# A change to a kernel

A Trainium2 kernel in raw Bass. Each change is traced through the code before it is run; then its result is given, and at the end why.

## The inputs

From the reference program:

~~~python
D_MODEL = 1024
BATCH = 1
SEQ = 512
DEPTH = 2
DEC_BATCH = 8
DEC_SEQ = 4
PAST_LEN = 4096
PAGE_SIZE = 128
MIX_WIDTH = D_MODEL
H_GLA = 4
DV_GLA = (MIX_WIDTH // 2) // H_GLA
DK_GLA = DV_GLA // 2
GATE_RANK = 16
GATE_TEMP = 16.0
H_RET = 4
DK_RET = (MIX_WIDTH // 2) // H_RET
DV_RET = DK_RET
D_FF = ((8 * D_MODEL // 3 + 127) // 128) * 128
CHUNK = 64
ROPE_BASE = 10000.0
EPS = 1e-6
PROJ_SIZES = (H_GLA * DK_GLA, H_GLA * DK_GLA, H_GLA * DV_GLA, H_GLA * DV_GLA, GATE_RANK,
              H_RET * DK_RET, H_RET * DK_RET, H_RET * DV_RET, H_RET * DV_RET)
PROJ_COLS = sum(PROJ_SIZES)
kernel_name = "hymba_gla_retnet_macaron_step"
_drawn_inputs = setup_inputs
def setup_inputs(seed: int = 0) -> dict:
    key = jax.random.key(seed)
    ks = jax.random.split(key, 16)
    f = jnp.float32
    nrm = lambda k, shape, s: jax.random.normal(k, shape, f) * s
    return {
        "x_prompt": nrm(ks[0], (BATCH, SEQ, D_MODEL), 1.0),
        "x_sample": nrm(ks[1], (DEC_BATCH, DEC_SEQ, D_MODEL), 1.0),
        "state_gla": nrm(ks[2], (DEPTH, DEC_BATCH, H_GLA, DK_GLA, DV_GLA), 2.0),
        "state_ret": nrm(ks[3], (DEPTH, DEC_BATCH, H_RET, DK_RET, DV_RET), 2.0),
        "norm_g": 1.0 + nrm(ks[4], (DEPTH, 6, D_MODEL), 0.05),
        "w1_gu": nrm(ks[5], (DEPTH, D_MODEL, 2 * D_FF), D_MODEL ** -0.5),
        "w1_down": nrm(ks[6], (DEPTH, D_FF, D_MODEL), D_FF ** -0.5),
        "w2_gu": nrm(ks[7], (DEPTH, D_MODEL, 2 * D_FF), D_MODEL ** -0.5),
        "w2_down": nrm(ks[8], (DEPTH, D_FF, D_MODEL), D_FF ** -0.5),
        "w_in": nrm(ks[9], (DEPTH, D_MODEL, PROJ_COLS), D_MODEL ** -0.5),
        "w_a2": nrm(ks[10], (DEPTH, GATE_RANK, H_GLA * DK_GLA), GATE_RANK ** -0.5),
        "b_a": nrm(ks[11], (DEPTH, H_GLA * DK_GLA), 0.1),
        "gn_gla": 1.0 + nrm(ks[12], (DEPTH, H_GLA * DV_GLA), 0.05),
        "gn_ret": 1.0 + nrm(ks[13], (DEPTH, H_RET * DV_RET), 0.05),
        "w_out": nrm(ks[14], (DEPTH, MIX_WIDTH, D_MODEL), MIX_WIDTH ** -0.5),
    }
def setup_inputs(seed=0):
    import zlib
    import numpy as np
    out = dict(_drawn_inputs(seed))
    spreads = {}
    factors = {}
    for name, (base, spread) in spreads.items():
        noise = np.random.default_rng([zlib.crc32(name.encode()), seed]).standard_normal(out[name].shape)
        drawn = base * np.exp(spread * noise) if base else spread * noise
        out[name] = __import__('jax').numpy.asarray(drawn.astype(out[name].dtype))
    for name, factor in factors.items():
        out[name] = (out[name] * factor).astype(out[name].dtype)
    return out
~~~

## The kernel

This version passes the check below. Parts that the changes do not touch are left out, as marked.

~~~python
from contextlib import ExitStack
import concourse.bass as bass
from concourse import mybir
F32 = mybir.dt.float32
F32R = mybir.dt.float32r
U8 = mybir.dt.uint8
ALU = mybir.AluOpType
ACT = mybir.ActivationFunctionType
AX = mybir.AxisListType
P = 128
EPS = 1e-6
LN_EXP = "natural_log_exp_and_others"
# ... lines 13 to 16 left out
CH = 128
LEVELS = (64, 32, 16, 8, 4, 2, 1)
X_PARTS = 4
class Signal:
    def __init__(self, sem, per_layer):
        self.sem, self.per = sem, per_layer
    def at(self, l, i):
        return l * self.per + (i + 1)
def const_layout(HR, T, TS, NS):
    cols, at = {}, 0
# ... lines 27 to 32 left out
def trunk_kernel(nc, x_prompt, x_sample, state_gla, state_ret, norm_g, w1_gu, w1_down, w2_gu, w2_down,
                 w_in, w_a2, b_a, gn_gla, gn_ret, w_out, consts, masks,
                 y_prompt, y_sample, gla_p, ret_p, gla_s, ret_s, gammas):
    DEPTH, NS, HG, DKG, DV = state_gla.shape
    HR, DKR = state_ret.shape[2:4]
    TP, D = x_prompt.shape[1:]
    DS = x_sample.shape[1]
    TS = NS * DS
    T = TP + TS
    HALF = T // 2
    TA = 2 * CH
# ... lines 44 to 47 left out
    KF = FF // P
    GR = w_a2.shape[1]
    NCH = TP // CH
    HA = HG + HR
    QT = HG * DKG // P
    NN = norm_g.shape[1]
    DOWN_KT = [(KF + UNITS - 1 - u) // UNITS for u in range(UNITS)]
# ... lines 55 to 60 left out
    V_BA = V_RET + DEPTH * HR
# ... lines 62 to 91 left out
    S = NCH
    QUADS = P // TS
    KR, KG = HR * P, QT * P
    IN_ORDER = (1, 2, 3, 0) + tuple(range(4, NIN))
    IN_BANK = [6, 0, 2, 4] + [2 * (t % 2) for t in range(4, NIN)]
    IN_SLOT_STEPS = {23: ("turn", 0), 24: ("scores", 0), 25: ("out", 0), 26: ("turn", 1)}
    HALF_STEPS = {"out": ("squares", "root"), "scores": ("scores", "state")}
    TURN_BANKS = (7, 4, 5)
    WARM_UP, AHEAD_OF_6 = 7, 4
# ... lines 101 to 108 stand in the diff
        def sb(name, shape, dt=F32):
            return ctx.enter_context(nc.sbuf_tensor(name, shape, dt))
        def sem(name):
            return ctx.enter_context(nc.semaphore(name))
        def sig(name, per_layer):
            return Signal(sem(name), per_layer)
        def overlay(*tensors):
            out = []
            with ExitStack() as place:
                for name, shape, dt in tensors:
                    out.append(place.enter_context(nc.sbuf_tensor(name, shape, dt)))
# ... lines 120 to 127 left out
        acc = sb("acc", [P, T])
        sq = sb("sq", [P, 2, T])
# ... lines 130 to 138 left out
        ret_state, gla_state, v_gla_s, v_split, k_split = overlay(
# ... lines 140 to 150 left out
        (qk_a, b_cum, e_buf, k_lvl, _, q_dec, k_dec, v_t, g_t, q_r, k_r, a_gla, a_gla_s, a_ret_s,
         w_a2_sb) = overlay(
# ... lines 153 to 160 left out
            ("a_gla_s", [TS, 2, 2, TS], F32), ("a_ret_s", [TS, HR, TS], F32),
            ("w_a2_sb", [2 * GR, QT * P], F32))
        v_tok, k_tok, a_ret, s_ret, o_tok, rms, v_ret_s = overlay(
            ("v_tok", [P, 2, HA, P], F32),
            ("k_tok", [P, HR * P + QT * P], F32),
            ("a_ret", [P, HR, CH], F32),
            ("s_ret", [P, 2, HR, DV], F32),
            ("o_tok", [P, HA, P], F32), ("rms", [P, 2, HA], F32), ("v_ret_s", [TS, HR, P], F32))
        v_rows, = overlay(("v_rows", [P, 2, HA, P], F32R))
        _, y_out, o_lo, o_hi = overlay(("ahead_of_v_t", [P, 7 * QT * T + QT * HALF], F32), ("y_out", [P, KD, T], F32),
                                       ("o_lo", [P, HA, T], F32R), ("o_hi", [P, HA, T], F32R))
        assert KD == HA == 2 * HR
        _, x_sq = overlay(("ahead_of_g_t", [P, (7 * QT + HA) * T + QT * HALF], F32), ("x_sq", [P, KD, T], F32))
        _, q_lvl = overlay(("ahead_of_g_t2", [P, (7 * QT + HA) * T + QT * HALF], F32), ("q_lvl", [P, QT, HALF], F32))
        _, w_third = overlay(("ahead_of_a_gla", [P, (7 * QT + 2 * HA + 2 * HR) * T + QT * HALF], F32),
                             ("w_third", [P, UNIT_KT, 2, P], F32R))
# ... lines 177 to 185 stand in the diff
        ps_row = ps.rearrange("p b c -> p (b c)")
        def pair(i):
            at = 2 * i * 512 + 512 - TA
            return ps_row[:, at:at + T]
        def bank_part(bank, a):
            return ps[:, bank, 512 - TA:512] if a == 0 else ps[:, bank + 1, 0:T - TA]
        ROOM = 512 - (T - TA)
        STATS_PLACE = ((slice(0, TA), ps[:, 0, 0:TA]), (slice(TA, TA + ROOM), ps[:, 1, T - TA:512]),
                       (slice(TA + ROOM, T), ps[:, 3, T - TA:T - TA + T - TA - ROOM]))
# ... lines 195 to 197 left out
        ident, ones, eps = c("ident"), c("ones"), c("eps")
# ... lines 199 to 221 left out
        y_sq, y_read = sig("y_sq", 3 * KD + 4), sig("y_read", 3 * KD + 4)
        acc_step = sig("acc_step", 3 * (KD - 2))
        post_sum, post_log, post_ready = sig("post_sum", 3 * 2), sig("post_log", 3 * 2), sig("post_ready", 3 * 2)
        x_ready = sig("x_ready", 3 * 2 * KP)
        y_scaled = sig("y_scaled", 3 * 2 * KP)
        gate_scaled, up_scaled = sig("gate_scaled", 2 * KF), sig("up_scaled", 2 * KF)
        gate_silu, h_prod = sig("gate_silu", 2 * KF), sig("h_prod", 2 * KF)
        hh_ready, h_ready = sig("hh_ready", 2 * KF), sig("h_ready", 2 * KF)
        in_read = sig("in_read", NIN)
        z_ready, z_abs, z_min = sig("z_ready", 1), sig("z_abs", 1), sig("z_min", 1)
        z_exp, z_ln, log_gate, b_ready = sig("z_exp", 1), sig("z_ln", 1), sig("log_gate", 1), sig("b_ready", 1)
        swapped, rot_parts, rotated = sig("swapped", 2 * HR), sig("rot_parts", 2 * HR), sig("rotated", 2 * HR)
        silu_done = sig("silu_done", HA)
        diff_ready, exp_ready, prod_ready = sig("diff_ready", NL + 1), sig("exp_ready", NL + 2), sig("prod_ready", NL + 2)
        diag_prod = sig("diag_prod", 1)
# ... lines 237 to 248 stand in the diff
        v_high, v_low = sig("v_high", 2), sig("v_low", 2)
        v_masked, s_delta, s_updated = sig("v_masked", HA), sig("s_delta", HA), sig("s_updated", HA)
        states_stored, states_loaded = sem("states_stored"), sem("states_loaded")
        oh_ready, ol_ready = sig("oh_ready", 3 * HA), sig("ol_ready", 3 * HA)
        y_turned, y_copied, y_copied_dve = sem("y_turned"), sem("y_copied"), sem("y_copied_dve")
        stored = sem("stored")
        block = ctx.enter_context(nc.Block())
        def out_slot(h):
            return (h % 2, h // 2) if h < HG else ((h - HG) // 2, 2 + (h - HG) % 2)
        CONV = (slice(0, TA), slice(TA, TP), slice(TP, T))
        def head_gain(l, h):
            return vecs[:, bass.ds(l * HG + ((V_GLA if h < HG else V_RET - HG) + h), 1)]
        def wait(eng, signal, l, i):
            eng.wait_ge(signal.sem, signal.at(l, i))
# ... lines 263 to 284 left out
        def weight_place(u, half, k0, n, keep, own=None):
            if own is not None:
                return own[:, k0:k0 + n, 0, :], own[:, k0:k0 + n, 1, :]
            if keep:
                at = sum(DOWN_KT[:u]) + k0
# ... lines 290 to 301 left out
        def _(sp):
# ... lines 303 to 307 left out
            def unit(g, u, rows, kt):
                sp.wait_ge(split_ready[split_slot(u, 1)], 2 * g + (u // 2 + 1))
                sp.sem_inc(units_issued, 1)
                sp.dma_start(raw[:, u, 0:kt, :], rows.rearrange("(k p) m -> p k m", p=P)).then_inc(raw_ready[u], 16)
            def k_parts(g, w, l, cols, kts):
                k0 = 0
# ... lines 314 to 348 left out
            sp.dma_start(y_sample.rearrange("b t d -> (b t) d"), y_tok[0:TS, NCH, :]).then_inc(stored, 16)
            sp.wait_ge(stored, 4 * 16)
        @block.gpsimd
        def _(pool):
# ... lines 353 to 355 left out
            def group(g, kts, order=UNIT_ORDER, keep=(), own={}):
                for i, (u, half) in enumerate(order):
                    _, k0, n = half_units(kts[u])[half]
                    hi, lo = weight_place(u, half, k0, n, u in keep, own.get(u))
                    pool.wait_ge(hi_split, g * (2 * UNITS) + (i + 1))
                    pool.tensor_tensor(lo, raw[:, u, k0:k0 + n, :], hi.bitcast(F32), ALU.subtract)\
                        .then_inc(split_ready[split_slot(u, half)], 1)
            def spread_sample(l):
                wait(pool, in_read, l, NIN - 1)
                for n, src, dst in ((HA, v_t, v_spread), (HR, k_r, k_spread[:, 0:HR, :]), (QT, k_dec, k_spread[:, HR:HR + QT, :])):
# ... lines 366 to 388 stand in the diff
                    with pool.Fori(1, UP_GROUPS) as i:
                        group(l * GROUPS + UP[f] + i, FULL_KT)
                    with pool.Fori(0, DOWN_GROUPS - 1) as i:
                        group(l * GROUPS + DOWN[f] + i, DOWN_KT)
                    group(l * GROUPS + DOWN[f] + KD - 1, DOWN_KT, keep=HELD_UNITS)
                    if f == 0:
                        wait(pool, a_high, l, 0)
                        pool.tensor_tensor(a_w[:, :, GR:2 * GR], a_raw[:, :, :], a_w[:, :, 0:GR].bitcast(F32),
                                           ALU.subtract).then_inc(a_split.sem, 1)
                        group(l * GROUPS + WIN, FULL_KT, own=THIRD_OWN)
# ... lines 399 to 405 stand in the diff
        def _(pe):
            for s in range(SPLIT_SLOTS):
                pe.sem_inc(split_used[s], 1)
            def wait_split(g, u, half):
                pe.wait_ge(split_ready[split_slot(u, half)], 2 * g + (u // 2 + 3))
# ... lines 411 to 416 left out
            def unit(g, u, kt, hi, lo, k0, bank, first, last, before_k=None, halves=(0, 1)):
# ... lines 418 to 438 left out
            def first_three(l, q, g0):
                for a in range(2):
                    for half, k0, n in half_units(KD):
# ... lines 442 to 444 left out
                        for k in range(n):
                            if a == 0 and k0 + k == STATS_AT[q] and (l, q) in STATS_BEHIND:
                                post_stats(*STATS_BEHIND[l, q], 1)
                            wait(pe, xs_ready, l, (q * 2 + a) * KD + k0 + k)
# ... lines 449 to 462 left out
            def ffn(l, f):
                g0 = l * GROUPS + UP[f]
                if f == 1:
                    wait(pe, s_updated, l, HA - 1)
# ... lines 467 to 476 left out
                def down_tile(m, par, before_k=None):
                    k0 = 0
# ... lines 479 to 547 left out
            def level_scores(l, n):
# ... lines 549 to 552 left out
                if n >= 2:
                    wait(pe, scores_taken, l, n - 1 if LEVELS[n - 1] < DS else n - 2)
                for c_ in range(NCH):
                    for hh in range(QT):
                        at = (c_ * QT + hh) * (CH // 2)
                        for p in range(2):
                            rows = slice(p * DKG, (p + 1) * DKG)
# ... lines 560 to 562 left out
                if m < DS:
                    wait(pe, scores_taken, l, n - 1)
                    pe.sem_inc(sample_begun, 1)
                    for hh in range(QT):
                        for p in range(2):
                            rows = slice(p * DKG, (p + 1) * DKG)
# ... lines 569 to 571 left out
            def diagonal_scores(l, sample):
# ... lines 573 to 575 left out
                t0, t1, n = (TP, T, TS) if sample else (0, TP, P)
# ... lines 577 to 581 left out
            def turn(l, c_):
                t0, b0 = c_ * CH, BANK0[c_]
# ... lines 584 to 587 left out
                elif c_ == 1:
                    wait(pe, o_normed, l, 0)
# ... lines 590 to 592 left out
                else:
                    wait(pe, o_normed, l, c_ - 2)
                    wait(pe, o_gated, l, c_ - 3)
# ... lines 596 to 602 left out
            def turn_sample(l, part):
                b0 = BANK0[S]
                if part == 0:
                    wait(pe, rows_spread, l, 0)
                    wait(pe, o_normed, l, NCH - 2)
                else:
                    wait(pe, o_gated, l, NCH - 3)
# ... lines 610 to 614 left out
            def scores(l, c_):
                t0, n, b0 = c_ * CH, (TS if c_ == S else CH), BANK0[c_]
                if c_ == S:
                    b0 = BANK0[NCH - 1] + 1
                    wait(pe, state_ready, l, NCH - 1)
# ... lines 620 to 631 left out
                for h in range(HG):
                    q, p = h // 2, h % 2
                    at = (HR + q) * P + p * DKG
# ... lines 635 to 637 left out
            def out(l, c_, heads=range(HR)):
                t0, b0 = c_ * CH, BANK0[c_]
                if 0 in heads:
                    wait(pe, a_ret_ready, l, c_)
                    if c_:
                        wait(pe, state_ready, l, c_ - 1)
                        wait(pe, qd_ready, l, c_ - 1)
                for h in range(HG if 0 in heads else 0):
                    q, p = h // 2, h % 2
                    a, i = out_slot(h)
                    o = ps[:, b0 + 2 * a, i * DV:(i + 1) * DV]
                    pe.matmul(o, a_gla[:, p, c_, q, :], v_tok[:, c_ % 2, h, :], start=True, stop=(c_ == 0))
                    if c_:
                        pe.matmul(o, q_dec[:, q, t0:t0 + CH], s_gla[:, (c_ - 1) % 2, p, q, :], start=False, stop=True)
                for h in heads:
                    a, i = out_slot(HG + h)
                    o = ps[:, b0 + 2 * a, i * DV:(i + 1) * DV]
                    mm = pe.matmul(o, a_ret[:, h, :], v_tok[:, c_ % 2, HG + h, :], start=True, stop=(c_ == 0))
                    if c_:
                        mm = pe.matmul(o, q_r[:, h, t0:t0 + CH], s_ret[:, (c_ - 1) % 2, h, :], start=False, stop=True)
# ... lines 658 to 678 stand in the diff
                    wait(pe, q_masked, l, 0)
# ... lines 680 to 705 stand in the diff
                if i == 0:
                    wait(pe, k_low, l, 0)
                if i >= 2:
                    wait(pe, s_updated, l, i - 2)
                else:
                    wait(pe, o_gated, l, S - 1)
                tile = HR + h // 2 if h < HG else h - HG
                keys = k_split[:, tile * P:(tile + 1) * P]
                for a in range(2):
                    mm = pe.matmul(ps[:, 2 * (i % 2) + a, :], keys,
                                   v_by_batch(i)[:, a * NS // 2:(a + 1) * NS // 2, :], start=True, stop=True)
# ... lines 717 to 724 left out
            def mixing_tail(l):
# ... lines 726 to 733 left out
                back(l, 2)
                out(l, 3, range(2, HR))
                turn_sample(l, 1)
                scores(l, S)
                out_sample(l, (0, 1))
                back(l, 3)
                out_sample(l, (2, 3))
                for h in range(HG, HA):
                    out_sample(l, (h,))
            def first_out_pair(l):
                g = l * GROUPS + WOUT
                for half, k0, n in half_units(KD):
# ... lines 746 to 753 stand in the diff
                            products(w_hi[:, s, k, :], w_lo[:, s, k, :], o_hi, o_lo, k0 + k, 4 + 2 * j, k0 + k == 0,
                                     k0 + k == KD - 1, parts=(0,))
                for j in range(2):
                    for half, k0, n in half_units(KD):
                        s = split_slot(j, half)
                        for k in range(n):
                            wait(pe, ol_ready, l, 2 * HA + k0 + k)
                            mm = products(w_hi[:, s, k, :], w_lo[:, s, k, :], o_hi, o_lo, k0 + k, 4 + 2 * j, k0 + k == 0,
                                          k0 + k == KD - 1, parts=(1,))
# ... lines 763 to 772 left out
            def last_out_tiles(l):
# ... lines 774 to 777 left out
                def part(u, a, half):
                    _, k0, n = half_units(KD)[half]
# ... lines 780 to 802 left out
            pe.transpose(ps[:, 5, 0:NV], vec_rows[0:NV, :], ident[0:NV, 0:NV]).then_inc(vec_turned, 1)
# ... lines 804 to 860 left out
        def _(act):
# ... lines 862 to 865 left out
            def pre_square(l, q, j):
                act.activation(x_sq[:, 2 * j:2 * j + 2, :], x[:, 2 * j:2 * j + 2, :], ACT.Square).then_inc(xsq_ready.sem, 1)
            def root(dst, src, i, log_sig, ready_sig, l):
                act.activation(dst, src, ACT.Ln, bias=eps, scale=1.0 / D).then_inc(log_sig.sem, 1)
                wait(act, log_sig, l, i)
                act.activation(dst, dst, ACT.Exp, scale=-0.5).then_inc(ready_sig.sem, 1)
# ... lines 872 to 874 left out
            def split_high(g, u, kts, halves_of=(0, 1), keep=False, own=None):
                for half in halves_of:
                    if half == 0:
                        act.wait_ge(raw_ready[u], g * 16 + 16)
                    _, k0, n = half_units(kts[u])[half]
# ... lines 880 to 882 left out
                    act.activation(hi, raw[:, u, k0:k0 + n, :], ACT.Copy).then_inc(hi_split, 1)
# ... lines 884 to 890 left out
            def pre_norm(l, q, first=0):
# ... lines 892 to 922 left out
                act.activation(rstd_pre[:, :], rstd_pre[:, :], ACT.Exp, scale=-0.5).then_inc(pre_ready.sem, 1)
            def up_pair(l, f, i, next_kts, units=((0, 1), (2, 3))):
                for par in range(2):
                    at = l * gate_scaled.per + i * 2 + (f * KF + par + 1)
                    act.wait_ge(gate_scaled.sem, at)
                    act.activation(tmp[:, 0, :], tmp[:, 0, :], ACT.Silu).then_inc(gate_silu.sem, 1)
                    act.wait_ge(h_prod.sem, at)
# ... lines 930 to 959 left out
            def evict(l, q, m, cols=slice(0, T)):
# ... lines 961 to 963 left out
                act.activation(sq[:, m % 2, cols], tile, ACT.Square).then_inc(y_sq.sem, 1)
# ... lines 965 to 1012 left out
            def swap_halves(l, t):
                n = t - ROT0
                src, hd = (q_r if n < HR else k_r)[:, n % HR, :], DKR // 2
# ... lines 1016 to 1019 left out
                act.activation(tmp[hd:2 * hd, 1, :], src[0:hd, :], ACT.Copy).then_inc(swapped.sem, 1)
            def act_step(l, kind, c_):
                n, b0 = TS if c_ == S else CH, BANK0[c_]
                if kind == "turn":
                    wait(act, turned, l, c_)
                    if c_:
                        wait(act, state_delta, l, c_ - 1)
                    if c_ >= 2:
                        wait(act, o_ready, l, c_ - 2)
                    for i in range(2):
                        act.activation(v_tok[:, c_ % 2, 4 * i:4 * i + 4, :],
                                       ps[:, b0 + i, :].rearrange("p (h v) -> p h v", v=DV), ACT.Copy)
                    act.activation(k_tok[:, KR:KR + KG], ps[:, b0 + 3, 0:KG], ACT.Copy).then_inc(v_tok_ready.sem, 1)
                elif kind == "squares":
                    wait(act, o_ready, l, c_)
                    for a in range(2):
                        o = act.activation(sq[0:n, a, 0:4 * DV], ps[0:n, b0 + 2 * a, :], ACT.Square)
                    o.then_inc(o_sq.sem, 1)
                elif kind == "root":
                    if c_ < 2:
                        act.preload_act_table_set(LN_EXP)
                    wait(act, o_ms, l, c_)
                    act.activation(rms[0:n, 1, :], rms[0:n, 0, :], ACT.Ln, bias=eps[0:n], scale=1.0 / DV)\
                        .then_inc(o_log.sem, 1)
                    wait(act, o_log, l, c_)
# ... lines 1045 to 1050 stand in the diff
                    o = act.activation(v_t[:, 4 * a:4 * a + 4, 0:CH],
                                       ps[:, BACK_BANKS[0][a], :].rearrange("p (h t) -> p h t", t=CH), ACT.Copy)
                o.then_inc(first_copied.sem, 1)
            def take_sample(l, part):
                wait(act, turned, l, S + part)
                bank = ps[:, BANK0[S] + part, :].rearrange("p (h v) -> p h v", v=DV)
                act.activation((v_gla_s, v_ret_s)[part][:, :, :], bank[0:TS], ACT.Copy)
                act.activation(v_split[:, HG * part:HG * part + HG, :], bank, ACT.Copy).then_inc(v_high.sem, 1)
            def take_sample_keys(l):
                act.activation(k_split[:, KR:KR + KG], ps[:, BANK0[S] + 3, 0:KG], ACT.Copy)
                wait(act, k_decayed, l, 0)
                act.activation(k_split[:, 0:KR], tmp[:, 0, 0:KR], ACT.Copy).then_inc(k_high.sem, 1)
            def store_prompt_states(l):
                last = NCH - 1
# ... lines 1065 to 1070 left out
            def high_outputs(l, part):
                if part == 0:
                    wait(act, first_gated, l, 0)
                wait(act, o_gated, l, (0, NCH - 2, S - 1)[part])
# ... lines 1075 to 1080 left out
            def store_sample_state(l, i):
# ... lines 1082 to 1086 left out
                elif h % 2:
                    wait(act, s_updated, l, i)
                    act.dma_start(gla_s[l, :, h - 1:h + 1].rearrange("b p k v -> (p k) b v"),
                                  gla_state[:, h // 2, :, :]).then_inc(states_stored, 16)
            act.preload_act_table_set(LN_EXP)
            act.dma_start(x_tok[0:TS, NCH, :], x_sample.rearrange("b t d -> (b t) d")).then_inc(loaded, 16)
# ... lines 1093 to 1100 left out
            for l in range(DEPTH):
                for n in (1, 5):
                    g = vecs[:, (l * NN + n) * KD:(l * NN + n + 1) * KD]
                    act.activation(g, g, ACT.Copy, scale=0.5).then_inc(vec_ready, 1)
            for l in range(DEPTH):
# ... lines 1106 to 1112 left out
                for q in range(QT):
                    o = act.activation(e_buf[:, q, :], pair(2 + q), ACT.Abs,
                                       bias=vecs[:, bass.ds(l * QT + (V_BA + q), 1)])
                o.then_inc(z_abs.sem, 1)
                wait(act, z_abs, l, 0)
                act.activation(e_buf[:, :, :], e_buf[:, :, :], ACT.Exp, scale=-1.0).then_inc(z_exp.sem, 1)
                wait(act, z_exp, l, 0)
                act.activation(e_buf[:, :, :], e_buf[:, :, :], ACT.Ln, bias=ones[:, 0:1]).then_inc(z_ln.sem, 1)
                for t in range(SCAN_SLOT, NIN):
# ... lines 1122 to 1141 left out
                    if t >= G0:
                        wait(act, in_read, l, t)
                        act.activation(g_t[:, t - G0, :], g_t[:, t - G0, :], ACT.Silu).then_inc(silu_done.sem, 1)
                    if t in IN_SLOT_STEPS:
                        kind, c_ = IN_SLOT_STEPS[t]
                        for part in HALF_STEPS.get(kind, (kind,)):
                            act_step(l, part, c_)
                act_step(l, "turn", 2)
                act.preload_act_table_set(LN_EXP)
                act_step(l, "turn", 3)
                act_step(l, "squares", 2)
                act_step(l, "root", 2)
                take_sample(l, 0)
                act_step(l, "squares", 3)
                take_sample(l, 1)
                act_step(l, "root", 3)
                take_sample_keys(l)
# ... lines 1159 to 1166 stand in the diff
                up(l, 1)
                post_norm(l, 2, l * GROUPS + DOWN[1], down_unit)
            for n, (chunks, half) in enumerate(((range(0, 2), 0), (range(0, 2), 1), (range(2, 4), 0))):
                act.wait_ge(y_turned, n + 1)
                for c_ in chunks:
                    act.activation(y_tok[:, c_, half * W:(half + 1) * W], ps[:, 2 * c_ + half, :], ACT.Copy)\
                        .then_inc(y_copied, 1)
            act.wait_ge(y_turned, 5)
            act.activation(y_tok[0:TS, NCH, 0:W], ps[0:TS, 0, :], ACT.Copy).then_inc(y_copied, 1)
            act.wait_ge(states_stored, DEPTH * STATE_DMAS)
        @block.vector
        def _(dve):
# ... lines 1179 to 1192 left out
            def up(l, f):
                with dve.Fori(0, UP_GROUPS) as i:
                    for par in range(2):
                        at = l * gate_scaled.per + i * 2 + (f * KF + par + 1)
# ... lines 1197 to 1202 left out
                        dve.wait_ge(gate_silu.sem, at)
                        dve.wait_ge(up_scaled.sem, at)
                        dve.tensor_tensor(tmp[:, 0, :], tmp[:, 0, :], tmp[:, 1, :], ALU.mult).then_inc(h_prod.sem, 1)
                        dve.wait_ge(hh_ready.sem, at)
# ... lines 1207 to 1209 left out
                        dve.wait_ge(h_ready.sem, at)
# ... lines 1211 to 1219 left out
            def residual(l, q, pre=None):
# ... lines 1221 to 1223 left out
                for a in range(2):
                    n = TOK[a].stop - TOK[a].start
                    wait(dve, post_ready, l, 2 * q + a)
                    def scale_y(j):
                        yj = y_buf(q)[:, 2 * j:2 * j + 2, TOK[a]]
                        dve.tensor_tensor(yj, yj, acc[:, TOK[a]].rearrange("p (k t) -> p k t", k=1).broadcast_to([P, 2, n]),
                                          ALU.mult).then_inc(y_scaled.sem, 1)
# ... lines 1231 to 1246 left out
            def take_tile(l, t):
# ... lines 1248 to 1251 left out
                src, r = pair(IN_BANK[t] // 2), rstd_pre[:, :]
                if t == 0:
                    dve.tensor_tensor(tmp[0:2 * GR, 0, :], src[0:2 * GR], r[0:2 * GR], ALU.mult).then_inc(in_read.sem, 1)
# ... lines 1255 to 1258 left out
                scale = DKG ** -0.5 if kind == "qk_a" and i < QT else 1.0
                dve.scalar_tensor_tensor(out=out[:, i, :], in0=src, scalar=scale, in1=r, op0=ALU.mult,
                                         op1=ALU.mult).then_inc(in_read.sem, 1)
            def rotate(l, n):
                buf, scale = (q_r, 1.0) if n < HR else (k_r, DKR ** -0.5)
# ... lines 1264 to 1266 left out
                dve.scalar_tensor_tensor(out=buf[:, n % HR, :], in0=buf[:, n % HR, :], scalar=scale, in1=cos,
                                         op0=ALU.mult, op1=ALU.mult).then_inc(rot_parts.sem, 1)
                wait(dve, rot_parts, l, n)
                dve.tensor_tensor(buf[:, n % HR, :], buf[:, n % HR, :], tmp[:, 1, :], ALU.add).then_inc(rotated.sem, 1)
# ... lines 1271 to 1289 left out
            def products(l, s):
                queries, keys = qk_a[:, 0:QT, :], qk_a[:, QT:2 * QT, :]
                j = STEPS.index(s)
                wait(dve, exp_ready, l, j)
                if s == "q":
                    dve.tensor_copy(chunk_decay[:, :, 0:NCH], e_buf[:, :, CH - 1:TP:CH])
                    dve.tensor_copy(chunk_decay[:, :, NCH:NCH + NS], e_buf[:, :, TP + DS - 1:T:DS])
                    dve.tensor_tensor(q_dec[:, :, :], queries, e_buf[:, :, :], ALU.mult).then_inc(prod_ready.sem, 1)
                elif s == "k":
                    dve.tensor_tensor(k_dec[:, :, :], keys, e_buf[:, :, :], ALU.mult).then_inc(prod_ready.sem, 1)
                else:
# ... lines 1301 to 1307 left out
                    dve.tensor_tensor(q_lvl[:, :, 0:w // 2].rearrange("p q (n m) -> p q n m", m=m),
                                      by_block(queries, w, m)[:, :, :, 1, :],
                                      by_block(e_buf, w, m)[:, :, :, 1, :], ALU.mult).then_inc(prod_ready.sem, 1)
            def take_scores(l, n):
# ... lines 1312 to 1315 left out
                for p in range(2):
                    if n < NL:
                        m = LEVELS[n]
                        mask = msk[:, n * (CH // 2):(n + 1) * (CH // 2)]
                        nb = CH // (2 * m)
# ... lines 1321 to 1324 left out
                        if m < DS:
                            nb = TS // (2 * m)
# ... lines 1327 to 1342 left out
            def turn_keys(l, c_):
# ... lines 1344 to 1350 left out
                o.then_inc((k_decayed if c_ == S else k_tok_ready).sem, 1)
            def low_values(l, part):
                wait(dve, v_high, l, part)
                low, heads = slice(P // 2, P), slice(HG * part, HG * part + HG)
                dve.tensor_tensor(v_split[low, heads, :], ps[low, BANK0[S] + part, :].rearrange("p (h v) -> p h v", v=DV),
                                  v_split[low, heads, :].bitcast(F32), ALU.subtract).then_inc(v_low.sem, 1)
            def low_keys(l):
# ... lines 1358 to 1363 left out
                o.then_inc(k_low.sem, 1)
            def decay_scores(l, c_):
                t0 = c_ * CH
                wait(dve, ret_scores, l, c_)
                if c_ == S:
                    dve.tensor_tensor(a_ret_s.rearrange("p h t -> p (h t)"), ps[0:TS, BANK0[NCH - 1] + 1, 0:HR * TS],
                                      c("decay_mask_s", TS), ALU.mult).then_inc(a_ret_ready.sem, 1)
                else:
                    if c_:
                        wait(dve, o_ready, l, c_ - 1)
                    dve.tensor_tensor(a_ret.rearrange("p h t -> p (h t)"), ps[:, BANK0[c_], :], c("decay_mask"),
                                      ALU.mult).then_inc(a_ret_ready.sem, 1)
                if 0 < c_ < S:
                    q = q_r[:, :, t0:t0 + CH]
                    dve.tensor_tensor(q, q, c("q_decay").rearrange("p (h t) -> p h t", h=HR), ALU.mult)\
                       .then_inc(qd_ready.sem, 1)
            def update_states(l, c_):
                wait(dve, state_delta, l, c_)
                new, old = c_ % 2, (c_ - 1) % 2
                if c_ >= 1:
                    wait(dve, o_ready, l, c_ - 1)
                    wait(dve, state_ready, l, c_ - 1)
                b0 = BANK0[c_]
                for q in range(QT):
                    delta = ps[:, b0 + 3, (QT + q) * DV:(QT + q + 1) * DV]
                    for p in range(2):
                        rows = slice(p * DKG, (p + 1) * DKG)
# ... lines 1391 to 1404 left out
            def sum_squares(l, c_):
                n = TS if c_ == S else CH
                wait(dve, o_sq, l, c_)
                if c_:
                    wait(dve, o_normed, l, c_ - 1)
                dve.tensor_reduce(rms[0:n, 0, :], sq[0:n, :, 0:4 * DV].rearrange("p a (h v) -> p a h v", v=DV), AX.X,
                                  ALU.add).then_inc(o_ms.sem, 1)
            def norm_outputs(l, c_):
                n = TS if c_ == S else CH
                wait(dve, o_root, l, c_)
                if c_:
                    wait(dve, o_turned, l, c_ - 1)
                for a in range(2):
                    o = dve.tensor_tensor(o_tok[0:n, 4 * a:4 * a + 4, :],
                                          ps[0:n, BANK0[c_] + 2 * a, :].rearrange("p (h v) -> p h v", v=DV),
                                          rms[0:n, 0, 4 * a:4 * a + 4].rearrange("p (h v) -> p h v", v=1)
                                          .broadcast_to([n, 4, DV]), ALU.mult)
                o.then_inc(o_normed.sem, 1)
            def gate_outputs(l, c_):
                t0, n = c_ * CH, TS if c_ == S else CH
                wait(dve, silu_done, l, HA - 1)
                if c_ == 0:
                    wait(dve, first_copied, l, 0)
                    for a in range(2):
                        v = v_t[:, 4 * a:4 * a + 4, 0:CH]
                        o = dve.tensor_tensor(v, v, g_t[:, 4 * a:4 * a + 4, 0:CH], ALU.mult)
                    o.then_inc(first_gated.sem, 1)
                    return
                wait(dve, o_turned, l, c_)
                for a in range(2):
                    o = dve.tensor_tensor(v_t[:, 4 * a:4 * a + 4, t0:t0 + n],
# ... lines 1436 to 1441 stand in the diff
                    dve.scalar_tensor_tensor(out=o_lo[:, h, CONV[part]], in0=v_t[:, h, CONV[part]], scalar=head_gain(l, h),
                                             in1=o_hi[:, h, CONV[part]].bitcast(F32), op0=ALU.mult, op1=ALU.subtract)\
                       .then_inc(ol_ready.sem, 1)
            def mask_values(l, i):
                h = UPDATE_ORDER[i]
                if i >= 2:
                    wait(dve, s_delta, l, i - 2)
                dve.tensor_tensor(v_by_batch(i), v_split[:, h:h + 1, :].bitcast(F32).broadcast_to([P, NS, DV]),
                                  c("batch_mask").rearrange("p (b x) -> p b x", x=1).broadcast_to([P, NS, DV]),
                                  ALU.mult).then_inc(v_masked.sem, 1)
            def update_sample_state(l, i):
# ... lines 1453 to 1455 left out
                if h < HG:
                    rows, q = slice(h % 2 * DKG, (h % 2 + 1) * DKG), h // 2
# ... lines 1458 to 1467 left out
            def dve_step(l, kind, c_):
                if kind == "turn":
                    turn_keys(l, c_)
                elif kind == "scores":
                    decay_scores(l, c_)
                elif kind == "state":
                    update_states(l, c_)
                elif kind == "squares":
                    sum_squares(l, c_)
                elif kind == "root":
                    norm_outputs(l, c_)
                else:
                    gate_outputs(l, c_)
            dve.wait_ge(loaded, LOADS)
            dve.wait_ge(x_turned, 1)
            dve.tensor_copy(x[:, :, TP:T], ps[:, 4, 0:KD * TS].rearrange("p (d t) -> p d t", t=TS)).then_inc(x_ready.sem, 1)
            for d in range(KD):
                dve.wait_ge(x_turned, d + 2)
                dve.tensor_copy(x[:, d, 0:TP], ps[:, TURN_BANKS[d % 3], :]).then_inc(x_ready.sem, 1)
# ... lines 1487 to 1503 left out
            for l in range(DEPTH):
# ... lines 1505 to 1508 left out
                for t in IN_ORDER:
# ... lines 1510 to 1521 left out
                    if t == UNITS:
# ... lines 1523 to 1528 left out
                        dve.memset(a_gla_s.rearrange("p a x t -> p (a x t)"), 0.0).then_inc(a_zeroed.sem, 1)
# ... lines 1530 to 1554 left out
                dve_step(l, "scores", 2)
                dve_step(l, "state", 2)
                dve_step(l, "turn", 3)
                dve_step(l, "back", 0)
                dve_step(l, "scores", 3)
                dve_step(l, "squares", 2)
                dve_step(l, "root", 2)
                dve_step(l, "state", 3)
                low_values(l, 0)
                dve_step(l, "back", 2)
                dve_step(l, "turn", S)
                dve_step(l, "squares", 3)
                dve_step(l, "scores", S)
                low_values(l, 1)
                dve_step(l, "root", 3)
# ... lines 1570 to 1581 stand in the diff
                    mask_values(l, i + 2)
                for m in range(KD):
                    add_squares(l, 1, m)
                    for i in DELTAS_BEHIND.get(m, ()) if m > 1 else ():
                        update_sample_state(l, i)
                        if i + 2 < HA:
# ... lines 1588 to 1594 left out
            for c_ in range(NCH // 2, NCH):
                dve.tensor_copy(y_tok[:, c_, W:2 * W], ps[:, 2 * c_ + 1, :]).then_inc(y_copied_dve, 1)
            dve.wait_ge(y_turned, 5)
            dve.tensor_copy(y_tok[0:TS, NCH, W:2 * W], ps[0:TS, 2, :]).then_inc(y_copied_dve, 1)
# ... lines 1599 to 1602 left out
def _tables(np, HR, DKR, TP, NS, DS):
    TS = NS * DS
    T = TP + TS
# ... lines 1606 to 1627 left out
    same = j[None, :] // DS == j[:, None] // DS
# ... lines 1629 to 1639 left out
    parts.append(np.eye(CH, dtype=bool))
    return tab, np.concatenate(parts, 1).astype(np.float32), [float(g) for g in gam]
def kernel(**inputs):
# ... lines 1643 to 1649 left out
    DEPTH, NS, HG, DKG, DV = given["state_gla"].shape
    HR, DKR = given["state_ret"].shape[2:4]
    B, TP, D = given["x_prompt"].shape
    DS = given["x_sample"].shape[1]
# ... lines 1654 to 1664 left out
~~~

## The check

Each version is built for the chip and then run in the instruction-level simulator with its race detector on. The run must end, and the outputs must be finite and agree with the reference within bounds. A version can fail by a data race, a semaphore race, a deadlock, NaN or inf, wrong values, a read of memory that it has not written, or a refusal by the build. The simulator fills memory that was never written with NaN and refuses most reads of bytes that still belong to an earlier tile.

## Change 1, to the kernel above

~~~diff
--- before.py
+++ after.py
@@ -101,8 +101,8 @@
     STATS_AT, SUMS_AT = (2, 2, 4), 3
     assert NCH == 4
     BANK0 = (4, 4, 0, 4, 0)
-    BACK_BANKS = ((2, 3), (5, 7), (1, 3), (5, 7), (1, 3))
-    BACK_S_AT = 6
+    BACK_BANKS = ((2, 3), (5, 7), (1, 3), (5, 7))
+    SUMS_S_AT = 3
     DELTAS_BEHIND = {1: (0, 1), 2: (2, 3), 3: (4,), 4: (5, 6), 5: (7,)}
     UPDATE_ORDER = tuple(range(HG, HA)) + tuple(range(HG))
     with ExitStack() as ctx:
@@ -177,9 +177,8 @@
         _, w_fourth = overlay(("ahead_of_fourth", [P, 7 * QT * T + QT * HALF - 2 * UNIT_KT * P], F32),
                               ("w_fourth", [P, UNIT_KT, 2, P], F32R))
         sb("h_place", [P, 2 * KF * T])
-        QW = NS * TS
-        q_gla_s = acc[:, 0:QT * QW].rearrange("p (q t) -> p q t", t=QW)
-        q_ret_s = v_tok[:, 0].rearrange("p h v -> p (h v)")[:, 0:HR * QW].rearrange("p (h t) -> p h t", t=QW)
+        SW = HA * TS
+        q_ret_s = acc[:, 0:HR * TS].rearrange("p (h t) -> p h t", t=TS)
         def v_by_batch(i):
             return v_rows[:, (i + 1) % 2].rearrange("p h v -> p (h v)")[:, 0:NS * DV].rearrange("p (b v) -> p b v", b=NS)
         ps = ctx.enter_context(nc.psum_tensor("ps", [P, 8, 512], F32))
@@ -237,12 +236,12 @@
         scores_ready, scores_taken, a_zeroed = sig("scores_ready", NL + 2), sig("scores_taken", NL + 2), sig("a_zeroed", 1)
         NSTEP = NCH + 1
         turned, v_tok_ready, k_tok_ready = sig("turned", NSTEP + 1), sig("v_tok_ready", NCH), sig("k_tok_ready", NCH)
-        qd_ready, q_zeroed, q_masked = sig("qd_ready", NCH - 1), sig("q_zeroed", 1), sig("q_masked", 1)
+        qd_ready, sample_gated, q_masked = sig("qd_ready", NCH - 1), sig("sample_gated", 1), sig("q_masked", 1)
         ret_scores, a_ret_ready = sig("ret_scores", NSTEP), sig("a_ret_ready", NSTEP)
         state_delta, state_ready = sig("state_delta", NCH), sig("state_ready", NCH)
         o_ready, o_sq, o_ms = sig("o_ready", NSTEP), sig("o_sq", NSTEP), sig("o_ms", NSTEP)
-        o_log, o_root, o_normed = sig("o_log", NSTEP), sig("o_root", NSTEP), sig("o_normed", NSTEP)
-        o_turned, o_gated = sig("o_turned", NSTEP), sig("o_gated", NSTEP - 1)
+        o_log, o_root, o_normed = sig("o_log", NSTEP), sig("o_root", NSTEP), sig("o_normed", NCH)
+        o_turned, o_gated = sig("o_turned", NCH), sig("o_gated", NSTEP - 1)
         first_copied, first_gated = sig("first_copied", 1), sig("first_gated", 1)
         rows_spread = sig("rows_spread", 1)
         k_decayed, k_high, k_low = sig("k_decayed", 1), sig("k_high", 1), sig("k_low", 1)
@@ -366,23 +365,13 @@
                     o = pool.tensor_copy(dst.rearrange("p h (o t) -> p h o t", o=QUADS),
                                          src[:, :, TP:T].rearrange("p h (o t) -> p h o t", o=1).broadcast_to([P, n, QUADS, TS]))
                 o.then_inc(rows_spread.sem, 1)
-            def mask_queries(l):
+            def decay_queries(l):
                 pool.wait_ge(tables_loaded, 16)
-                wait(pool, o_ready, l, NCH - 2)
                 pool.sem_inc(mask_begun, 1)
-                pool.memset(acc[:, :], 0.0)
-                pool.memset(v_tok[:, 0], 0.0).then_inc(q_zeroed.sem, 1)
-                wait(pool, q_zeroed, l, 0)
                 q_decay = c("q_decay").rearrange("p (h b t) -> p h b t", h=HR, b=1)[:, :, :, 0:DS]
-                for n, src, dst in ((QT, q_dec, q_gla_s), (HR, q_r, q_ret_s)):
-                    for b0, nb in ((0, NS - 1), (NS - 1, 1)):
-                        t0, at, step_ = TP + b0 * DS, b0 * (TS + DS), (TS + DS if nb > 1 else DS)
-                        scale = q_decay if n == HR else ones[:, 0:n * DS].rearrange("p (h b t) -> p h b t", h=n, b=1)
-                        o = pool.tensor_tensor(
-                            dst[:, :, at:at + nb * step_].rearrange("p h (b t) -> p h b t", b=nb)[:, :, :, 0:DS],
-                            src[:, :, t0:t0 + nb * DS].rearrange("p h (b t) -> p h b t", b=nb),
-                            scale.broadcast_to([P, n, nb, DS]), ALU.mult)
-                o.then_inc(q_masked.sem, 1)
+                pool.tensor_tensor(q_ret_s.rearrange("p h (b t) -> p h b t", t=DS),
+                                   q_r[:, :, TP:T].rearrange("p h (b t) -> p h b t", t=DS),
+                                   q_decay.broadcast_to([P, HR, NS, DS]), ALU.mult).then_inc(q_masked.sem, 1)
             for l in range(DEPTH):
                 for f in range(2):
                     group(l * GROUPS + UP[f], FULL_KT, UNIT_ORDER if l or f else PAIR_ORDER, own=THIRD_OWN)
@@ -399,7 +388,7 @@
                         with pool.Fori(1, len(IN_GROUPS)) as i:
                             group(l * GROUPS + WIN + i, FULL_KT)
                         spread_sample(l)
-                        mask_queries(l)
+                        decay_queries(l)
                         group(l * GROUPS + WOUT, FULL_KT)
                         group(l * GROUPS + WOUT + 1, FULL_KT, own=LAST_OWN)
         @block.tensor
@@ -658,21 +647,17 @@
                 if HR - 1 in heads:
                     mm.then_inc(o_ready.sem, 1)
             def back(l, c_):
-                n = TS if c_ == S else CH
                 ahead_of_wait(pe)
                 wait(pe, o_normed, l, c_)
                 if c_ == 0:
                     wait(pe, in_read, l, NIN - 2)
-                elif c_ < S:
+                else:
                     wait(pe, state_ready, l, c_)
                     if c_ == NCH - 1:
                         wait(pe, a_ret_ready, l, S)
-                else:
-                    wait(pe, k_low, l, 0)
                 for h in range(HA):
                     a, i = out_slot(h)
-                    mm = pe.transpose(ps[:, BACK_BANKS[c_][h // 4], h % 4 * n:(h % 4 + 1) * n],
-                                      o_tok[0:n, 4 * a + i, :], ident[0:n, 0:n])
+                    mm = pe.transpose(ps[:, BACK_BANKS[c_][h // 4], h % 4 * CH:(h % 4 + 1) * CH], o_tok[:, 4 * a + i, :], ident)
                 mm.then_inc(o_turned.sem, 1)
             def out_sample(l, heads):
                 if heads[0] == 0:
@@ -680,26 +665,26 @@
                     pe.wait_ge(states_loaded, l * STATE_LOADS + STATE_LOADS)
                     pe.sem_inc(sample_begun, 1)
                     wait(pe, v_low, l, 0)
-                    wait(pe, k_decayed, l, 0)
                 if heads[0] == HG:
                     wait(pe, v_low, l, 1)
                     wait(pe, a_ret_ready, l, S)
-                def place(h):
-                    a, i = out_slot(h)
-                    return ps[0:TS, BANK0[S] + 2 * a, i * DV:(i + 1) * DV]
                 for h in heads:
-                    pe.matmul(place(h), a_gla_s[:, h % 2, h // 2, :] if h < HG else a_ret_s[:, h - HG, :],
-                              v_gla_s[:, h, :] if h < HG else v_ret_s[:, h - HG, :], start=True, stop=False)
-                for b in range(NS):
-                    for h in heads:
+                    t0 = h * TS
+                    pe.matmul(ps[:, 0, t0:t0 + TS], v_gla_s[:, h, :] if h < HG else v_ret_s[:, h - HG, :],
+                              a_gla_s[:, h % 2, h // 2, :] if h < HG else a_ret_s[:, h - HG, :], start=True, stop=False)
+                    for b in range(NS):
+                        at = slice(b * DS, (b + 1) * DS)
                         if h < HG:
                             rows = slice(h % 2 * DKG, (h % 2 + 1) * DKG)
-                            queries, state = q_gla_s[rows, h // 2, b * TS:(b + 1) * TS], gla_state[rows, h // 2, b, :]
+                            state, queries = gla_state[rows, h // 2, b, :], q_dec[rows, h // 2, TP + b * DS:TP + (b + 1) * DS]
                         else:
-                            queries, state = q_ret_s[:, h - HG, b * TS:(b + 1) * TS], ret_state[:, h - HG, b, :]
-                        mm = pe.matmul(place(h), queries, state, start=False, stop=(b == NS - 1))
+                            state, queries = ret_state[:, h - HG, b, :], q_ret_s[:, h - HG, at]
+                        mm = pe.matmul(ps[:, 0, t0 + b * DS:t0 + (b + 1) * DS], state, queries, start=False, stop=(b == NS - 1))
                 if heads[-1] == HA - 1:
                     mm.then_inc(o_ready.sem, 1)
+            def sample_sums(l):
+                wait(pe, o_sq, l, S)
+                pe.matmul(ps[:, 1, 0:SW], ones, sq[:, 0, 0:SW], start=True, stop=True).then_inc(o_ms.sem, 1)
             def sample_delta(l, i):
                 h = UPDATE_ORDER[i]
                 wait(pe, v_masked, l, i)
@@ -746,8 +731,8 @@
                     for j in range(2):
                         wait_split(g, j, half)
                     for k in range(n):
-                        if k0 + k == BACK_S_AT:
-                            back(l, S)
+                        if k0 + k == SUMS_S_AT:
+                            sample_sums(l)
                         wait(pe, ol_ready, l, k0 + k)
                         for j in range(2):
                             s = split_slot(j, half)
@@ -1045,6 +1030,14 @@
                     act.activation(rms[0:n, 0, :], rms[0:n, 1, :], ACT.Exp, scale=-0.5).then_inc(o_root.sem, 1)
                     if c_ < 2:
                         act.preload_act_table(ACT.Silu)
+            def square_sample(l):
+                wait(act, o_ready, l, S)
+                act.activation(sq[:, 0, 0:SW], ps[:, 0, 0:SW], ACT.Square).then_inc(o_sq.sem, 1)
+            def root_sample(l):
+                wait(act, o_ms, l, S)
+                act.activation(sq[:, 1, 0:SW], ps[:, 1, 0:SW], ACT.Ln, bias=eps, scale=1.0 / DV).then_inc(o_log.sem, 1)
+                wait(act, o_log, l, S)
+                act.activation(sq[:, 1, 0:SW], sq[:, 1, 0:SW], ACT.Exp, scale=-0.5).then_inc(o_root.sem, 1)
             def copy_first(l):
                 wait(act, o_turned, l, 0)
                 for a in range(2):
@@ -1159,8 +1152,8 @@
                 store_prompt_states(l)
                 high_outputs(l, 0)
                 high_outputs(l, 1)
-                act_step(l, "squares", S)
-                act_step(l, "root", S)
+                square_sample(l)
+                root_sample(l)
                 high_outputs(l, 2)
                 post_norm(l, 1, l * GROUPS + WOUT, out_unit, after_tile=store_behind)
                 pre_norm(l, 2, AHEAD_OF_6)
@@ -1436,6 +1429,15 @@
                                           ps[:, BACK_BANKS[c_][a], 0:4 * n].rearrange("p (h t) -> p h t", t=n),
                                           g_t[:, 4 * a:4 * a + 4, t0:t0 + n], ALU.mult)
                 o.then_inc(o_gated.sem, 1)
+            def gate_sample(l):
+                v = v_t[:, :, TP:T]
+                wait(dve, o_sq, l, S)
+                dve.tensor_tensor(v, ps[:, 0, 0:SW].rearrange("p (h t) -> p h t", t=TS), g_t[:, :, TP:T], ALU.mult)\
+                   .then_inc(sample_gated.sem, 1)
+                wait(dve, sample_gated, l, 0)
+                wait(dve, o_root, l, S)
+                dve.tensor_tensor(v, v, sq[:, 1, 0:SW].rearrange("p (h t) -> p h t", t=TS), ALU.mult)\
+                   .then_inc(o_gated.sem, 1)
             def low_outputs(l, part):
                 for h in range(HA):
                     wait(dve, oh_ready, l, part * HA + h)
@@ -1570,12 +1572,10 @@
                 low_keys(l)
                 dve_step(l, "back", 3)
                 low_outputs(l, 0)
+                low_outputs(l, 1)
+                gate_sample(l)
+                low_outputs(l, 2)
                 mask_values(l, 0)
-                low_outputs(l, 1)
-                dve_step(l, "squares", S)
-                dve_step(l, "root", S)
-                dve_step(l, "back", S)
-                low_outputs(l, 2)
                 mask_values(l, 1)
                 for i in range(2):
                     update_sample_state(l, i)
~~~

### Trace

1. Hunks in order.
   - `BACK_BANKS` loses its fifth pair, and `BACK_S_AT = 6` becomes `SUMS_S_AT = 3`.
   - `q_gla_s` goes. `q_ret_s` becomes `acc[:, 0:128]`, with HR=4 and TS=32, so SW=8*32=256.
   - `q_zeroed` becomes `sample_gated`. `o_normed` and `o_turned` shrink from 5 to 4 per layer.
   - Pool's masking becomes one multiply, without its wait on `o_ready`.
   - `back` handles chunks only. `out_sample` writes V-major into bank 0, and `sample_sums` writes bank 1.
   - ACT gains `square_sample` and `root_sample`. DVE gains `gate_sample`, and `mask_values(l, 0)` moves later.

2. Does the swapped product compute the same thing? The old code had lhsT = a[key, query] and rhs = v[key, dv]. The new code has lhsT = `v_gla_s[:, h, :]` [32,128] and rhs = `a_gla_s[:, h % 2, h // 2, :]` [32,32], giving out[dv, query]. The state product has lhsT state[k, dv] and rhs four query columns, giving out[dv, 4]. For h=0, b=0 it writes columns 0:4; h=1, b=3 writes 32+12:32+16; h=7, b=7 writes 224+28:256. Each batch's queries meet only their own state, so zero-padded queries are no longer needed. Row ranges match: `rows` is 0:64 or 64:128 on both operands.

3. Written bits in bank 0. A `start=True` matmul clears the whole bank's bits on the quadrants written, as the Trainium skill's PSUM page states. Head h opens columns 32h:32h+32, then its eight state matmuls add on set bits. Head h+1 opens only after head h's b=7, because the head loop is now outermost. Cleared bits of finished heads lose no data. `back(l, 3)` between heads 1 and 2 writes banks 5 and 7. The last b alone carries `stop`; the same page says `last_mm` has no observable effect.

4. Row tiles in bank 0. Old `place(h)` put odd GLA heads in bank 2. Now head 0 (rows 0:64) and head 1 (rows 64:128) both hit bank 0. The PSUM page says that writes of different row tiles of one tiling mode to one bank × quadrant can collide. The sequence is 64@0 (h0, b=7), 32@0 (h1 opening), then 64@64 (h1, b=0). A K=32 matmul always separates the two K=64 tiles. The old code also sent 32@0 and then 64@64 into bank 2, with one matmul to bank 0 between them. The skill does not say whether differing modes overlap, so this stays a risk, and no printed line closes it.

5. Earlier contents of bank 0. `turn_sample(l, 0)` fills it, then `take_sample(0)` and `low_values(l, 0)` read it. `wait(pe, v_low, l, 0)` covers both, since v_low follows v_high. Heads 4 to 7 also wait v_low 1 and `a_ret_ready` S.

6. The removed `wait(pe, k_decayed, l, 0)` guarded bank 2, which `out_sample` no longer writes. `back(l, S)`'s wait on k_low is gone too. The next printed writes to banks 2 and 3 are in `sample_delta`. At i=0 it waits `k_low`, and i=1 follows on the same queue. Printed out tiles use banks 4 to 7.

7. Pool's query write. `q_r[:, :, TP:T]` viewed as [128,4,8,4] times `q_decay` [128,4,1,4] broadcast gives equal shapes, all in SBUF. `spread_sample` has already waited `in_read` NIN-1, and it reads the rotated `k_r` there. The printed `decay_scores` alters only chunk columns of q_r. Is acc free that early? Its printed earlier reader is `scale_y` in the residual, ahead of in_read on DVE. Mixing-phase uses in omitted lines cannot be judged. The old `o_ready` NCH-2 wait protected v_tok slot 0, no longer written by Pool. PE waits `q_masked` before reading; the later `add_squares` on acc follows o_ready S through ACT. `mask_begun` now comes earlier.

8. `q_dec` is read directly at TP + 4b. It is written whole by `products(l, "q")`, and `out(l, c_)` read its chunk columns earlier on PE. The old masked copy scaled it by `ones`, so the values are unchanged.

9. Squares and sums. ACT waits `o_ready` S and writes `sq[:, 0, 0:256]`. Chunk 3's squares were consumed before this, as ACT's `root` 3 waited `o_ms` 3. PE waits `o_sq` S and multiplies `ones` by sq into bank 1, columns 0:256. Every partition gets the sum over 128 dv, matching `1.0 / DV`. The width of `ones` is in omitted lines. Bank 1 is free: `turn_sample` part 1 waited gate 2 (`o_gated` NCH-3), and v_low 1 covered both of its readers.

10. Root. ACT waits `o_ms` S, i.e. 5l+5. DVE supplies four increments and PE the fifth. PE's follows `o_sq` S, which ACT issues after meeting `o_ms` 3, so the fifth cannot stand in for the fourth. Ln is followed by an `o_log` wait, then Exp. `LN_EXP` was preloaded before turn 3.

11. Gate. DVE waits `o_sq` S, so ACT's read of bank 0 has ended before DVE reads it. PE and ACT use bank 1 meanwhile. The first product has one PSUM input. The second follows `sample_gated` (at = l+1) and `o_root` S. Head order 32h matches v_t and g_t. `rows_spread` was waited by `turn_sample`, so Pool's read of `v_t[:, :, TP:T]` precedes this write.

12. Reuse afterwards. `high_outputs(l, 2)` waits `o_gated` S-1 = index 3, the sample gate. ACT then evicts into sq[:, 0] and sq[:, 1], whose PE and DVE reads have finished. `sample_delta` 0 and 1 wait the same index before overwriting banks 0 and 1.

13. Counts. `norm_outputs` increments o_normed for chunks 0 to 3 only, and `back` does the same for o_turned; both per-layer sizes are 4. `o_gated` stays 4: chunks 1, 2, 3 and the sample.

14. Deadlock test. PE at k=3 has needed only ol_ready 0 to 2 from `low_outputs(l, 0)`. ACT's `high_outputs` 0 and 1 precede `square_sample`. PE then passes o_sq, gives o_ms; ACT gives o_root, DVE gives o_gated, ACT gives oh_ready part 2, and DVE gives ol_ready for PE's parts=(1,) loop. `mask_values(l, 0)` later delays only `sample_delta`. No cycle appears.

15. `mask_values(l, 0)` writes v_rows slot 1 after out(3)'s read, established by o_sq 3. `mask_values(l, 1)` writes slot 0, which no longer holds queries.

16. Weighing: the arithmetic, counts and wait chains hold. The riskiest new access is bank 0 written from both row halves in close succession; next is acc written earlier, closed in print by `wait(pool, in_read, l, NIN - 1)`. Neither gives a certain fault, so a pass is forecast, with a bank conflict as the chief alternative.

Verdict before the run: it passes the check (chance of passing: 72 in 100).

### Result

The version failed with a data race.

~~~text
PsumBankConflict: PSUM bank conflict (core 0): PE WRITE(ps) and the earlier PE WRITE(ps) both use PSUM bank 0, partitions 0-31, and nothing orders them: the earlier instruction is PE instruction #4945 and engine PE is only synchronized with PE instructions through #4922. PSUM collision: two Tensor Engine matmuls from different row tiles (stationary operands at SBUF partitions 0 and 64, tiling mode 64x128) write the same PSUM bank quadrant (partitions 0-127 and 0-127) without ordering. The PE array runs different row tiles of one tiling mode concurrently; on trn2 this is NRT error 1004 (PSUM_COLLISION) at 4 or more fp32 columns per matmul and silently wrong sums at 1-2 columns.
Prior Instruction I-4616 :  PE Matmult out=[dt.float32@ps_set+28:[[4096, 128], [1, 4]]] in=[dt.float32@q_dec_set+540:[[1088, 64], [1, 4]], dt.float32@gla_state_set+896:[[2048, 64], [1, 128]]] start_tensor_calc=False stop_tensor_calc=True tile_size=(64, 128) tile_position=(0, 0) 
Current Instruction I-4618 :  PE Matmult out=[dt.float32@ps_set+32:[[4096, 128], [1, 4]]] in=[dt.float32@q_dec_set+70144:[[1088, 64], [1, 4]], dt.float32@gla_state_set+131072:[[2048, 64], [1, 128]]] start_tensor_calc=False stop_tensor_calc=False tile_size=(64, 128) tile_position=(64, 0) 
~~~

## Trying a fix

Step 4 found it: the writes at columns 28 (head 0, partition 0) and 32 (head 1, partition 64) share 64x128 mode and bank 0. For the detector, the K=32 opener between orders nothing. A repair by a completion wait needs one at each row-half change; grouping even heads before odd leaves one.

~~~diff
--- before.py
+++ after.py
@@ -244,4 +244,5 @@
         o_turned, o_gated = sig("o_turned", NCH), sig("o_gated", NSTEP - 1)
         first_copied, first_gated = sig("first_copied", 1), sig("first_gated", 1)
+        even_heads = sig("even_heads", 1)
         rows_spread = sig("rows_spread", 1)
         k_decayed, k_high, k_low = sig("k_decayed", 1), sig("k_high", 1), sig("k_low", 1)
@@ -666,4 +667,6 @@
                     pe.sem_inc(sample_begun, 1)
                     wait(pe, v_low, l, 0)
+                if heads[0] == 1:
+                    wait(pe, even_heads, l, 0)
                 if heads[0] == HG:
                     wait(pe, v_low, l, 1)
@@ -681,4 +684,6 @@
                             state, queries = ret_state[:, h - HG, b, :], q_ret_s[:, h - HG, at]
                         mm = pe.matmul(ps[:, 0, t0 + b * DS:t0 + (b + 1) * DS], state, queries, start=False, stop=(b == NS - 1))
+                if heads[0] == 0:
+                    mm.then_inc(even_heads.sem, 1)
                 if heads[-1] == HA - 1:
                     mm.then_inc(o_ready.sem, 1)
@@ -721,7 +726,7 @@
                 turn_sample(l, 1)
                 scores(l, S)
-                out_sample(l, (0, 1))
+                out_sample(l, (0, 2))
                 back(l, 3)
-                out_sample(l, (2, 3))
+                out_sample(l, (1, 3))
                 for h in range(HG, HA):
                     out_sample(l, (h,))
~~~

Heads 0 and 2 use rows 0 to 63, heads 1 and 3 rows 64 to 127. Head 2's last matmul raises `even_heads`, and PE waits for l+1 before head 1, so the only same-mode crossing is ordered. Each head still opens and closes its own columns. The added semaphore counts once per layer. Hidden risks are likely the longer life of `q_dec` beside `w_fourth` and the early write to `acc`; a pass is favoured. Chance of passing: 72 in 100.

The patched version passed the check.

The run confirms the repair: the race is gone, and neither feared risk, both partly guesses at left-out lines, showed. The patched version was not run on a chip. The patch cures the fault, since head 2's completion is awaited before head 1. It gives up the head order (0, 1), (2, 3) and any overlap across that wait; the V-major layout in bank 0 stays. The wait and the regrouping were not tested apart. A completion wait was not the only possible repair: separate banks for the two row halves, as before the change, would also remove the pair. Writes of differing modes still meet in bank 0 without a wait, such as head 1's 32-row opener at partition 0 and its 64-row tile at 64; the check let them pass, and no chip run tested them.

## Why change 1 failed

The rule comes from the message and the Trainium skill's PSUM page: matmuls from different row tiles of one tiling mode may not write one bank and quadrant unordered, and software has to supply the order.

Before the change `place(h)` protected these lines: `BANK0[S] + 2 * a`, with `a` equal to `h % 2` for the GLA heads, kept the two 64-row tiles in separate banks.

A chip may meet the fault too: the page measured error 1004 at four or more fp32 columns, and each of these writes has four. Whether the intervening matmul would keep this pair apart in time was not tested.

The trace in hindsight. Step 4 found the place and the rows, and said that no printed line closes the risk. Yet it set "A K=32 matmul always separates the two K=64 tiles" beside that, and the forecast still favoured a pass. Being between two matmuls in the queue is not a wait for the first to complete. The TensorE page describes row tiles running concurrently, and the failing loop had no wait between head 0's b=7 and head 1's b=0.

The code before the change offered a plain contrast: in `out_sample` its 64-row tiles at 0 and 64 never shared a bank. Step 4 noted that the odd heads had been in bank 2, but the precedent it took from there was a 32-row opener before a 64-row tile, which is not a pair of one mode.

Step 16 then named the right alternative but ranked a pass above it. Its claim that the wait chains hold was false for bank 0, where no wait ordered the two row halves. Step 12 was also loose on a point that did not decide the run: of the two, only `sample_delta` 0 overwrites banks 0 and 1, while `sample_delta` 1 writes banks 2 and 3.

To carry over. When matmul outputs are packed into fewer PSUM banks, list the stationary operand's start partition and the tile size for each write to a bank; two different row tiles of one mode that write the same quadrant need separate banks or real synchronization, and a matmul issued between them should not be counted as that.
